# A change to a kernel

A Trainium2 kernel in raw Bass. Each change is traced through the code before it is run; then its result is given, and at the end why.

## The inputs

From the reference program:

~~~python
D_MODEL = 1024
BATCH = 1
SEQ = 512
DEPTH = 2
PLE_DIM = 256
HEAD_DIM = 64
SB_WIDTH = D_MODEL // 4
SB_HEADS = SB_WIDTH // HEAD_DIM
MLA_WIDTH = D_MODEL // 2
MLA_HEADS = MLA_WIDTH // HEAD_DIM
MLA_NOPE_DIM = 64
MLA_ROPE_DIM = 32
MLA_V_DIM = HEAD_DIM
MLA_Q_RANK = 384
MLA_KV_RANK = 256
CONV_WIDTH = D_MODEL // 4
CONV_K = 3
MIX_WIDTH = SB_WIDTH + MLA_WIDTH + CONV_WIDTH
IN_SIZES = (SB_WIDTH, SB_WIDTH, SB_WIDTH,
            MLA_Q_RANK, MLA_KV_RANK, MLA_ROPE_DIM,
            CONV_WIDTH, CONV_WIDTH, CONV_WIDTH)
IN_WIDTH = sum(IN_SIZES)
D_FF = 2816
Q_BLOCK = 128
ROPE_BASE = 10000.0
EPS = 1e-6
NEG_INF = -1e30
N_HEADS_A = 12
N_KV_A = 4
IDX_HEADS = 8
IDX_DIM = 64
IDX_ROPE_DIM = 32
TOPK_MAX = 256
DIL_PATTERNS = ((128, 1), (512, 4), (2048, 16))
HEADS_PER_DIL = 4
N_MEM_HEADS = 4
MEM_TOKENS = 256
D_FF_2 = ((8 * D_MODEL // 3 + 255) // 256) * 256
BLK = 128
ROPE_THETA = 10000.0
NEG = -1e30
A_IN = sum(A_SIZES)
B_IN = sum(B_SIZES)
def setup_inputs(seed=0):
    out = dict(first_inputs(seed))
    for name, value in second_inputs(seed + 1).items():
        if name != "x":
            out[name + "_2"] = value
    return out
def setup_inputs(seed=0):
    import zlib
    import numpy as np
    out = dict(_drawn_inputs(seed))
    spreads = {}
    factors = {'g_mla_q': 6.565,
     'g_mla_kv': 4.512,
     'g_ple_pre': 3.488,
     'l0_norm_mix_2': 7.922,
     'l0_norm_mem_2': 8.0,
     'l0_norm_ffn_2': 7.766,
     'l1_norm_mix_2': 8.0,
     'l1_norm_mem_2': 22.373,
     'l1_norm_ffn_2': 21.551}
    for name, (base, spread) in spreads.items():
        noise = np.random.default_rng([zlib.crc32(name.encode()), seed]).standard_normal(out[name].shape)
        drawn = base * np.exp(spread * noise) if base else spread * noise
        out[name] = __import__('jax').numpy.asarray(drawn.astype(out[name].dtype))
    for name, factor in factors.items():
        out[name] = (out[name] * factor).astype(out[name].dtype)
    return out
~~~

## The kernel

This version passes the check below. Parts that the changes do not touch are left out, as marked.

~~~python
from contextlib import ExitStack, contextmanager
from dataclasses import dataclass
import numpy as np
import concourse.bass as bass
from concourse import mybir
P = 128
D, S, DEPTH = 1024, 512, 2
KD = D // P
QB = S // P
PLE = 256
HD = 64
FF = 2816
KF = FF // P
# ... lines 14 to 25 left out
TAKEN = -3e38
TILES = 8
DOWN = (8, 8, KF - 16)
PLAIN = 4
PAIRS = (KF - PLAIN) // 2
PRODUCTS = 7
HALF = S // 2
HALF_K = KD // 2
EARLY_M = 4
EARLY_PIECES = 12
UP_PIECES, DOWN_PIECES = 2 * PLAIN, EARLY_PIECES + 3 * (KD - EARLY_M)
FFN_PIECES = UP_PIECES + DOWN_PIECES
FFNS = 2 * DEPTH + 2
RING = 4
AHEAD = 8
IN_A, IN_DSA, IN_DIL = 18, 18, 20
LAYER_PIECES = 2 * FFN_PIECES + IN_A + MH + KD + 2 + KD
PIECES = DEPTH * LAYER_PIECES + (IN_DSA + 4 + KD + FFN_PIECES) + (IN_DIL + 4 + KD // 2 + FFN_PIECES)
V_POST1, V_POST2, V_PRE_MIX, V_POST_MIX, V_PRE2, V_PRE_PLE, V_POST_PLE, V_NEXT = range(0, 64, 8)
V_MQ, V_MKV, V_CONV = 64, 67, 69
V_PRE1 = V_CONV + 6
NV = V_PRE1 + 8
W_FFN0, W_MIX1, W_FFN1, W_FINAL, W_MEM0, W_MEM1, W_FIRST = range(0, 56, 8)
W_INV = 56
NW = W_INV + 3
C_ID, C_TRI, C_ONEN, C_PMLA, C_PFULL, C_PIDX = range(0, 6 * P, P)
# ... lines 52 to 57 left out
ALU, ACT, AX = mybir.AluOpType, mybir.ActivationFunctionType, mybir.AxisListType
# ... lines 59 to 73 left out
        for i, per in self.loops:
# ... lines 75 to 77 left out
    def full(self, s, k=1):
        self.items[s.name] = self.items.get(s.name, 0) + k
        return self._value(s) + self.credit.get(s.name, 0)
# ... lines 81 to 83 left out
    def now(self, s):
        return self._value(s) + self.credit.get(s.name, 0)
    @contextmanager
    def loop(self, n):
        self.calls += 1
        key = (str(self.e.engine), self.calls)
        self.e.nop(nofuse=True)
        with self.e.Fori(0, n) as i:
            before = dict(self.items)
            self.loops.append((i, self.trips.get(key, {})))
            yield i
            self.loops.pop()
        per = {s: v - before.get(s, 0) for s, v in self.items.items()}
        self.trips[key] = per
        for s, v in per.items():
            self.items[s] = before.get(s, 0) + n * v
def program(nc, A, trips):
# ... lines 101 to 107 left out
    def sb(name, shape, dt=F32, offset=None):
        n = int(np.prod(shape[1:])) * (2 if dt == BF16 else 4)
        o = region(-(-n // 32) * 32) if offset is None else offset
        return nc.alloc_sbuf_tensor_at(name, list(shape), dt, offset=o)
    KB = 1024
    X = sb("X", [P, KD, S])
    HHo, HLo = region(16 * KB), region(16 * KB)
    HH = sb("HH", [P, KD, S], F32R, offset=HHo)
    HL = sb("HL", [P, KD, S], F32R, offset=HLo)
# ... lines 117 to 127 left out
    Y = sb("Y", [P, KD, S], offset=Yo)
# ... lines 129 to 133 left out
    VALL = sb("VALL", [P, DEPTH * NV + NW])
    VL = sb("VL", [P, NV])
    tabM = sb("tabM", [P, 2, S])
# ... lines 137 to 140 left out
    WIT = sb("WIT", [P, QB, IDXH], offset=RYo)
    ar = region(88 * KB)
    slot_at += [ar + 72 * KB, ar + 80 * KB, ar + 28 * KB, ar + 36 * KB, ar + 64 * KB, SQo, Yo + 8 * KB]
    raw = [sb(f"raw{j}", [P, TILES * P], offset=o) for j, o in enumerate(slot_at)]
    WL = [sb(f"WL{j}", [P, TILES * P], F32R, offset=o) for j, o in enumerate(slot_at)]
    WH = [sb(f"WH{j}", [P, TILES * P], F32R, offset=o + 4 * KB) for j, o in enumerate(slot_at)]
    HID = sb("HID", [P, KF, S], offset=ar)
    HIDL = sb("HIDL", [P, KF, S], F32R, offset=ar)
    HIDH = sb("HIDH", [P, KF, S], F32R, offset=ar + KF * 2 * KB)
    BF = sb("BF", [P, KD, S], offset=ar + 8 * KB)
    sum_at = [ar + 48 * KB, ar + 56 * KB, ar + 72 * KB, ar + 80 * KB]
    TF = [sb(f"TF{i}", [P, HALF_K, HALF], offset=o) for i, o in enumerate(sum_at)]
    TL = [sb(f"TL{i}", [P, HALF_K, HALF], F32R, offset=o) for i, o in enumerate(sum_at)]
    TH = [sb(f"TH{i}", [P, HALF_K, HALF], F32R, offset=o + 4 * KB) for i, o in enumerate(sum_at)]
    DS = RY
    PROJ = sb("PROJ", [P, 20, S], offset=ar)
# ... lines 157 to 168 left out
    VMEM = {"dsa": sb("VMEMa", [P, MB, 4 * HD], offset=ar + 80 * KB), "dil": sb("VMEMb", [P, MB, 4 * HD], offset=ar + 48 * KB)}
    exch = sb("exch", [P, NE], offset=ar + 44 * KB)
    ST = sb("ST", [P, 2, 2, 4 * QB], offset=ar + 44 * KB + 1088)
    XT = sb("XT", [P, 2, 2, 4 * QB], offset=ar + 44 * KB + 1344)
    XD = sb("XD", [P, 2, 2, 4 * QB], offset=ar + 44 * KB + 1600)
    XM = sb("XM", [P, 2, QB, 2 * 4 * QB], offset=ar + 44 * KB + 1856)
# ... lines 175 to 181 stand in the diff
    PRAW = sb("PRAW", [P, 2, S], offset=HLo + 8 * KB)
# ... lines 183 to 186 left out
    PRT = {"mla": sb("PRTa", [P, 4 * S], offset=SQo)}
    PRT["dsa"] = PRT["dil"] = PRT["mem_dil"] = sb("PRTb", [P, 8 * S], offset=HHo)
# ... lines 189 to 191 left out
    POSI = sb("POSI", [P, S], I32, offset=HLo)
    POSF = sb("POSF", [P, S], offset=HLo + 2 * KB)
    ARG = sb("ARG", [P, 2, S], offset=HLo + 4 * KB)
    newF = sb("newF", [P, 2, S], offset=HHo)
    newI = sb("newI", [P, 2, S], offset=HHo + 4 * KB)
    PA, PB, PC, PD = (ctx.enter_context(nc.psum_tensor(f"ps{x}", [P, 2, S], F32)) for x in "ABCD")
# ... lines 198 to 200 left out
    def sem(name, start=0):
        credit[name] = start
        return ctx.enter_context(nc.semaphore(name))
    landed = [sem(f"w_landed{j}") for j in range(RING + 4)]
# ... lines 205 to 210 stand in the diff
    piece_used = sem("piece_used", AHEAD)
# ... lines 212 to 214 left out
    vec_ok = sem("vec_ok")
# ... lines 216 to 225 left out
    gs_ready, sg_ready, hidh_ready, hid_ready = map(sem, ("gs_ready", "sg_ready", "hidh_ready", "hid_ready"))
    gu_free = sem("gu_free")
# ... lines 228 to 249 left out
    pos_in, tab_saved = sem("pos_in"), sem("tab_saved")
# ... lines 251 to 254 left out
    W_AT = DEPTH * NV
    w_col = lambda c: VALL[:, W_AT + c:W_AT + c + 1]
    v_col = lambda c: VL[:, c:c + 1]
    C_CONV, C_SQ, C_SK, C_SV, C_CQ, C_KR = 0, 8, 10, 12, 14, 19
# ... lines 259 to 376 left out
        if which in ("mem_dsa", "mem_dil"):
# ... lines 378 to 385 left out
    quads = lambda bank: bank.rearrange("p (a n) -> p a n", a=2)
# ... lines 387 to 392 stand in the diff
    em_bank = lambda m: (PA if m < 2 else PB)[:, m % 2]
# ... lines 394 to 407 left out
    @block.sync
# ... lines 409 to 418 stand in the diff
                load(turn % RING, lag)
                turn += 1
        def rounds(pieces):
            with n.loop(pieces // RING):
                ring(RING)
# ... lines 424 to 430 left out
        def ffn(normed=True):
            nonlocal turn
            slots = part_slots(normed)
# ... lines 434 to 457 left out
            with n.loop(PAIRS - 1):
# ... lines 459 to 468 left out
                sp.wait_ge(part_used, n.full(part_used))
                part(a2, v, 0, a2_in)
                n.full(part_used, 2)
# ... lines 472 to 480 stand in the diff
            rounds(8)
            rounds(MH)
# ... lines 483 to 496 left out
    def _(pool):
# ... lines 498 to 500 left out
        turn = 0
# ... lines 502 to 507 left out
        def ring(pieces, tiles=TILES):
            nonlocal turn
            for _ in range(pieces):
                split(turn % RING, tiles)
                turn += 1
# ... lines 513 to 521 stand in the diff
            n.full(hl_ready, 2)
            split(RING, TILES)
# ... lines 524 to 526 left out
        def sums(slots, first):
# ... lines 528 to 541 left out
            pool.tensor_tensor(raw[slots[5]][:], raw[slots[2]][:], raw[slots[3]][:], ALU.add).then_inc(sum_ready, 1)
            n.full(sum_ready)
            pool.wait_ge(a2_in, n.full(a2_in, 16))
# ... lines 545 to 550 stand in the diff
# ... lines 551 to 565 left out
            sums(slots, True)
# ... lines 567 to 577 stand in the diff
            rounds(12)
            rounds(MH, KQ + KKV)
# ... lines 580 to 601 left out
    def _(pe):
# ... lines 603 to 683 left out
        def product(i, slots, out, start, hi, lo):
# ... lines 685 to 687 left out
            for half in range(2):
                o = out[:, tokens_of(half)]
                for k in range(HALF_K):
                    w = slice((half * HALF_K + k) * P, (half * HALF_K + k + 1) * P)
                    pe.matmul(o, WH[slot][:, w], hi[:, k], start=start and half == 0 and k == 0, stop=False, skip_group_check=True)
# ... lines 693 to 711 stand in the diff
            slots = part_slots(normed)
# ... lines 713 to 723 left out
            else:
# ... lines 725 to 730 left out
                pe.wait_ge(gu_free, n.room(gu_free))
                whole(gate_bank(3), SPARE)
# ... lines 733 to 740 stand in the diff
                for p in range(2):
                    pe.wait_ge(quad_done, n.full(quad_done, 4))
                    pair(p, slots)
            pe.wait_ge(quad_done, n.full(quad_done, 4))
            pair(0, slots)
            hid = n.now(hid_ready)
# ... lines 747 to 753 stand in the diff
                    for m in range(EARLY_M):
                        w = slice((j * EARLY_M + m) * P, (j * EARLY_M + m + 1) * P)
# ... lines 756 to 760 left out
            for m in range(KD):
                room = n.room(out_free) if normed else n.full(x_ready) - 2
                if m < EARLY_M:
                    continue
# ... lines 765 to 771 stand in the diff
            made, taken_before = n.now(em_done), n.now(pj_done)
# ... lines 773 to 944 left out
        def rotate(ropes, first=0):
# ... lines 946 to 1008 left out
        def attend(which, last_sums=None):
# ... lines 1010 to 1083 left out
        def heads_piece(which, slot, out, first_tile=0, done=piece_used):
# ... lines 1085 to 1093 left out
        def out_projection(which, normed=True):
# ... lines 1095 to 1188 left out
        for layer in range(DEPTH):
# ... lines 1190 to 1203 left out
        for kind in ("dsa", "dil"):
# ... lines 1205 to 1229 left out
    def _(act):
        n = Counts(act, credit, trips)
        def load(dst, src, s):
            act.dma_start(dst, src).then_inc(s, 16)
# ... lines 1234 to 1246 left out
        def rstd(src, out, size, ready, extra=0.0, w=S):
            act.activation(out[:, 0:w], src[:, 0:w], ACT.Ln, scale=-1.0 / size, bias=epsc[:, 0:1]).then_inc(act_step, 1)
            act.wait_ge(act_step, n.full(act_step))
            act.activation(out[:, 0:w], out[:, 0:w], ACT.Exp, scale=-0.5, bias=0.0 if not extra else lnsc[:, 0:1]).then_inc(ready, 1)
        def embed(m):
# ... lines 1252 to 1265 stand in the diff
                n.full(qs_taken)
            act.wait_ge(xms_ready, n.full(xms_ready))
            rstd(MS_X, RS, D, rs_ready)
        def input_norm(gain):
            for k in range(KD):
# ... lines 1271 to 1274 left out
                act.activation(x_bank(k), X[:, k], ACT.Copy).then_inc(x_held, 1)
# ... lines 1276 to 1298 stand in the diff
                act.wait_ge(gs_ready, n.full(gs_ready))
                act.activation(GS[:, j], GS[:, j], ACT.Silu).then_inc(sg_ready, 1)
            def high(i):
                landing = (a_in, None, None, b_in, ac_in, None, d_in)[i]
                if landing is None:
                    act.wait_ge(sum_ready, n.full(sum_ready))
                else:
                    act.wait_ge(landing, n.full(landing, 16))
                act.activation(WH[slots[i]][:], DX if i == 6 else raw[slots[i]][:], ACT.Copy).then_inc(part_hi, 1)
# ... lines 1308 to 1349 stand in the diff
                for p in range(2):
                    pair(p)
            pair(0, last=True)
# ... lines 1353 to 1362 stand in the diff
            if layer is not None:
                act.nop(nofuse=True)
                load(PRAW[:], A["p"][bass.ds(layer, 1)].rearrange("a p c n -> p (a c) n"), p_in)
                act.wait_ge(p_in, n.full(p_in, 16))
                act.activation(PH[:], PRAW[:], ACT.Copy).then_inc(p_ready, 1)
# ... lines 1368 to 1374 stand in the diff
                tab = tabs[i // 2][:, i % 2]
                act.wait_ge(tab_arg, n.full(tab_arg))
                act.activation(tab, tab, ACT.Sin).then_inc(tab_ok, 1)
                n.full(tab_ok)
            tables_for(LOG_EXP)
            if len(tabs) > 1:
# ... lines 1381 to 1394 stand in the diff
                    act.wait_ge(piece_used, n.full(piece_used, EARLY_PIECES))
                bank = PC[:, m % 2] if early_bank is None else early_bank(m)
                squares_room(m)
                act.nop(nofuse=True)
                act.activation(SQ[:, m % 2], bank, ACT.Square).then_inc(ysq_ready, 1)
                act.activation(Y[:, m], bank, ACT.Copy).then_inc(out_free, 1)
# ... lines 1401 to 1471 left out
        def attend(which):
# ... lines 1473 to 1497 left out
            for j in range(len(pairs) + late + weighed_late):
# ... lines 1499 to 1508 left out
                if group is not None:
                    act.wait_ge(pv_done, used_base + finished)
                    out, bank = heads_out(OH, PD[:, group % 2], which, group)
                    act.activation(out, bank, ACT.Copy).then_inc(oh_ready, 1)
# ... lines 1513 to 1515 left out
# ... lines 1516 to 1522 stand in the diff
# ... lines 1523 to 1529 left out
# ... lines 1530 to 1537 stand in the diff
            for m in range(KD + 1):
# ... lines 1539 to 1542 left out
                if m > 0:
# ... lines 1544 to 1546 left out
                    act.nop(nofuse=True)
# ... lines 1548 to 1554 stand in the diff
            n.full(pj_done, pieces + 4)
# ... lines 1556 to 1560 left out
            def memory_high(k):
                gain = w_col((W_MEM0 if kind == "dsa" else W_MEM1) + k)
# ... lines 1563 to 1585 left out
            else:
                dil_exponentials()
# ... lines 1588 to 1596 stand in the diff
# ... lines 1597 to 1601 left out
        def step(ins):
            ins.then_inc(dve_step, 1)
            dve.wait_ge(dve_step, n.full(dve_step))
# ... lines 1605 to 1609 left out
        def residual(post, gain):
            dve.wait_ge(ry_ready, n.full(ry_ready))
            for k in range(KD):
                if k > 0:
                    dve.wait_ge(x_ready, n.now(x_ready))
                dve.scalar_tensor_tensor(out=MS_X, in0=Y[:, k], scalar=v_col(post + k), in1=MS_Y,
                                         op0=ALU.mult, op1=ALU.mult).then_inc(dve_step, 1)
                n.full(dve_step)
                if k > 0:
                    low_part(k - 1, gain)
                dve.wait_ge(dve_step, n.now(dve_step))
                dve.tensor_tensor(X[:, k], X[:, k], MS_X, ALU.add).then_inc(x_ready, 1)
                n.full(x_ready)
                if k in (5, 7):
                    add_pair_of_squares(k - 3, 4 if k == 5 else 2)
            low_part(KD - 1, gain)
            add_pair_of_squares(6, 2)
            dve.wait_ge(dve_step, n.now(dve_step))
            dve.tensor_tensor(Y[:, 0], Y[:, 0], Y[:, 1], ALU.add).then_inc(xsum_ready, 1)
# ... lines 1629 to 1633 left out
        def sum_squares():
            dve.wait_ge(xs_ready, n.full(xs_ready, KD))
# ... lines 1636 to 1642 stand in the diff
# ... lines 1643 to 1645 left out
                ins = dve.tensor_tensor(Y[:, 0], Y[:, 0], x_square(k), ALU.add)
# ... lines 1647 to 1649 left out
                else:
                    ins.then_inc(xsum_ready, 1)
            def low_and_square(k):
                if gain is not None:
# ... lines 1654 to 1659 stand in the diff
                elif per[m % 2]:
                    dve.wait_ge(piece_used, n.full(piece_used, per[m % 2]))
# ... lines 1662 to 1673 left out
        def ffn(normed=True, embedding=False):
            dve.wait_ge(rs_ready, n.full(rs_ready))
# ... lines 1676 to 1690 stand in the diff
                    dve.wait_ge(sum_ready, n.full(sum_ready, 2 if i == 0 else 1))
                dve.tensor_tensor(WL[slots[i]][:], DX if i == 6 else raw[slots[i]][:], WH[slots[i]][:], ALU.subtract).then_inc(part_lo, 1)
            def scale(bank, half, sign):
# ... lines 1694 to 1706 left out
            def pair(p, at, prev=None, last=False):
                b0, b1, b2, b3 = pair_banks(p)
                near_at, far_at = bass.ds(at, 1), bass.ds(at + PAIRS, 1)
                finish = last_quad(p + 1, bass.ds(at + PAIRS - 1, 1)) if prev is not None else None
                low(2)
# ... lines 1712 to 1720 stand in the diff
                dve.wait_ge(part_used, n.full(part_used))
                dve.wait_ge(seeded, n.full(seeded, 2))
                n.full(seeded)
                dve.tensor_tensor(b1, b2, DS[:], ALU.add).then_inc(left_read, 1)
                dve.wait_ge(left_read, n.full(left_read))
# ... lines 1726 to 1763 stand in the diff
                for p in range(2):
# ... lines 1765 to 1788 stand in the diff
# ... lines 1789 to 1842 left out
        def low_of(src, c, which="mla"):
# ... lines 1844 to 1864 left out
        def turn(ropes, bank=None, first=0):
# ... lines 1866 to 1877 left out
        def attend(which, steps=None):
# ... lines 1879 to 1982 left out
            dve.scalar_tensor_tensor(out=PROJ[:, m], in0=mix_bank(p) if kind == "dsa" or p < 2 else PA[:, p % 2],
                                     scalar=HD ** -0.5 if m in QUERIES[kind] else 1.0, in1=RS[:],
                                     op0=ALU.mult, op1=ALU.mult).then_inc(pj_done, 1)
            n.full(pj_done)
        def memory_low(kind, some=range(KD)):
            for k in some:
                dve.wait_ge(ch_ready, n.full(ch_ready))
                dve.scalar_tensor_tensor(out=NL[:, k], in0=NRAW[:, k], scalar=w_col((W_MEM0 if kind == "dsa" else W_MEM1) + k),
                                         in1=NH[:, k], op0=ALU.mult, op1=ALU.subtract).then_inc(cl_ready, 1)
# ... lines 1992 to 2030 left out
        def angle(inv, tab, t):
            x, y = ARG[:, 0], ARG[:, 1]
            quarter, shift = ((0.25, np.pi / 2), (0.0, 0.0))[t]
            step(dve.tensor_scalar(x, POSF[:], w_col(W_INV + inv), None, ALU.mult))
            step(dve.tensor_scalar(y, x, 1.0 / TWO_PI, quarter, ALU.mult, ALU.add))
            step(dve.tensor_scalar(y, y, ROUND, None, ALU.add))
            step(dve.tensor_scalar(y, y, ROUND, None, ALU.subtract))
            for part in (PI_A, PI_B, PI_C):
                step(dve.scalar_tensor_tensor(out=x, in0=y, scalar=-part, in1=x, op0=ALU.mult, op1=ALU.add))
            step(dve.tensor_scalar(x, x, float(shift), 3.14159250, ALU.add, ALU.min))
            dve.tensor_scalar(tab[:, t], x, -3.14159250, None, ALU.max).then_inc(tab_arg, 1)
            dve.wait_ge(tab_arg, n.full(tab_arg))
# ... lines 2043 to 2053 left out
        for ins in (dve.memset(lnsc[:], float(np.log(MQ ** -0.5))),
                    dve.tensor_copy(mb[:], MRAW[:]), dve.tensor_copy(identb[:], ident)):
            ins.then_inc(dve_step, 1)
            n.full(dve_step)
        dve.wait_ge(dve_step, n.now(dve_step))
        with n.loop(DEPTH) as layer:
            dve.wait_ge(hl_ready, n.now(hl_ready))
            dve.nop(nofuse=True)
            dve.tensor_scalar(VL[:, 0:16], VALL[:, bass.ds(layer * NV, 16)], 0.5, None, ALU.mult)
            dve.tensor_scalar(VL[:, 16:], VALL[:, bass.ds(layer * NV + 16, NV - 16)], 1.0, None, ALU.mult).then_inc(vec_ok, 1)
            dve.wait_ge(vec_ok, n.full(vec_ok))
# ... lines 2065 to 2098 left out
        for kind in ("dsa", "dil"):
# ... lines 2100 to 2139 left out
            else:
# ... lines 2141 to 2160 left out
                dil_peaks()
# ... lines 2162 to 2169 stand in the diff
                                     op0=ALU.mult, op1=ALU.mult).then_inc(yb_ready, 1)
def constants():
# ... lines 2172 to 2176 left out
    inv = np.zeros((P, 3), np.float32)
# ... lines 2178 to 2209 left out
    def ffn(gate, up, down):
        nonlocal ffns
        for m in range(PLAIN):
            put(tiles(gate, m))
            put(tiles(up, m))
        for p in range(PAIRS):
            m = PLAIN + p
            for j, (block, k) in enumerate(((m, 0), (m + PAIRS, 0), (m + PAIRS, HALF_K), (m, HALF_K))):
                for half, w in enumerate((gate, up)):
                    pairs[ffns, p, j, :, half * HALF_K:(half + 1) * HALF_K] = tiles(w, block)[:, k:k + HALF_K]
        ffns += 1
        early = [tiles(down, m) for m in range(EARLY_M)]
        for ks in [(0,)] + [(k, k + 1) for k in range(1, KF - 1, 2)] + [(KF - 1,)]:
            put(*[t[:, k:k + 1] for k in ks for t in early])
        for m in range(EARLY_M, KD):
            t = tiles(down, m)
            for q in range(3):
                put(t[:, 8 * q:8 * q + DOWN[q]])
# ... lines 2228 to 2254 left out
    cols = np.concatenate([np.arange(h * HD, (h + 1) * HD) for h in order])
# ... lines 2256 to 2285 left out
def vectors(a, inv):
    cols = lambda g: np.asarray(g).reshape(-1, P).T
    out = []
    for l in range(DEPTH):
        nxt = a["g_ffn1_pre"][l + 1] if l + 1 < DEPTH else a["l0_norm_mix_2"]
        out += [cols(a[k][l]) for k in ("g_ffn1_post", "g_ffn2_post", "g_mix_pre", "g_mix_post", "g_ffn2_pre", "g_ple_pre", "g_ple_post")]
        out += [cols(nxt), cols(a["g_mla_q"][l]), cols(a["g_mla_kv"][l])]
        out += [cols(a["w_conv"][l, k]) for k in range(3)]
        out += [cols(a["g_ffn1_pre"][l])]
    out += [cols(a[k]) for k in ("l0_norm_ffn_2", "l1_norm_mix_2", "l1_norm_ffn_2", "final_norm_2", "l0_norm_mem_2", "l1_norm_mem_2")]
    out += [cols(a["g_ffn1_pre"][0]), inv]
    return np.ascontiguousarray(np.concatenate(out, 1))
def lay_out(a):
    chunks = lambda x: np.ascontiguousarray(x.T.reshape(-1, P, x.shape[0]).transpose(1, 0, 2))
    cf, inv, masks, exch = constants()
# ... lines 2301 to 2306 left out
def build(nc, arrays, trips):
    A = {k: nc.dram_tensor(f"in_{k}", v.shape, mybir.dt.from_np(v.dtype), kind="ExternalInput").ap() for k, v in arrays.items()}
    A["out"] = nc.dram_tensor("out_0", (KD, P, S), F32, kind="ExternalOutput").ap()
# ... lines 2310 to 2321 left out
~~~

## The check

Each version is built for the chip and then run in the instruction-level simulator with its race detector on. The run must end, and the outputs must be finite and agree with the reference within bounds. A version can fail by a data race, a semaphore race, a deadlock, NaN or inf, wrong values, a read of memory that it has not written, or a refusal by the build. The simulator fills memory that was never written with NaN and refuses most reads of bytes that still belong to an earlier tile. The race detector takes semaphore waits and drains, with what follows from them, as order. Queue order serves between TensorE's matmuls and transposes, except in the row-tile case below; on another engine it does not order a compute instruction's write after an earlier compute instruction's read, whatever the distance. It also counts as data races, when nothing orders them, two engines on one PSUM bank and 32-partition quadrant, reads included; two matmuls from different row tiles of one tiling mode into one bank and quadrant; and two Pool instructions in which different Q7 cores both read or both write the same 16 partitions, the cores being counted from each operand's start partition. A wait on an engine's compute instruction covers its earlier compute instructions. Most reads of SBUF or PSUM bytes last written under another tensor's name are refused, padding included.

## Change 1, to the kernel above

~~~diff
--- before.py
+++ after.py
@@ -175,7 +175,8 @@
     XN = sb("XN", [P, 2, 4 * QB], offset=ar + 44 * KB + 2880)
     XF = sb("XF", [P, 2, 4 * QB], offset=ar + 44 * KB + 3008)
     OH = {"dsa": sb("OHa", [P, KD, S], F32R, offset=ar + 56 * KB), "dil": sb("OHb", [P, KD // 2, S], F32R, offset=ar + 56 * KB), "mla": HH}
-    OL = {"dsa": sb("OLa", [P, KD, S], F32R, offset=ar + 16 * KB), "dil": sb("OLb", [P, KD // 2, S], F32R, offset=ar + 64 * KB), "mla": HL}
+    OL = {"dil": sb("OLb", [P, KD // 2, S], F32R, offset=ar + 64 * KB), "mla": HL}
+    OL["dsa"] = sb("OLa", [P, KD, S], F32R, offset=ar + 24 * KB)
     OH["mem_dil"], OL["mem_dil"] = OH["dil"], OL["dil"]
     PH = sb("PH", [P, 2, S], F32R, offset=HHo + 12 * KB)
     PL = sb("PL", [P, 2, S], F32R, offset=HLo + 12 * KB)
@@ -205,6 +206,8 @@
     a_in, c_in, b_in, a2_in, d_in, ac_in = map(sem, ("a_in", "c_in", "b_in", "a2_in", "d_in", "ac_in"))
     sum_ready, part_hi, part_lo, part_used = map(sem, ("sum_ready", "part_hi", "part_lo", "part_used"))
     seeded, left_read, quad_scaled, quad_silu, quad_done = map(sem, ("seeded", "left_read", "quad_scaled", "quad_silu", "quad_done"))
+    down_in = [sem(f"down_in{j}") for j in range(RING)]
+    down_hi, down_lo = sem("down_hi"), sem("down_lo")
     bf_ready, tf_ready, th_ready, tl_ready = map(sem, ("bf_ready", "tf_ready", "th_ready", "tl_ready"))
     w_hi = sem("w_hi")
     w_split = sem("w_split")
@@ -387,6 +390,8 @@
     tokens_of = lambda half: slice(half * HALF, (half + 1) * HALF)
     GQ = [Y[:, i // 2, tokens_of(i % 2)] for i in range(4)]
     down_bank = lambda m: (PA, PB)[m // 2][:, m % 2] if m < EARLY_M else PC[:, m % 2]
+    DOWN_TILES = [EARLY_M] + [TILES] * (EARLY_PIECES - 2) + [EARLY_M] + list(DOWN) * (KD - EARLY_M)
+    DOWN_AHEAD = {0: EARLY_PIECES + RING, 4: EARLY_PIECES + 7, 5: EARLY_PIECES + 10, 6: DOWN_PIECES}
     EARLY_K = [(0,)] + [(k, k + 1) for k in range(1, KF - 1, 2)] + [(KF - 1,)]
     pair_index = Tally("pair_index")
     x_bank = lambda k: (PC, PD)[k % 4 // 2][:, k % 2]
@@ -409,10 +414,10 @@
     def _(sp):
         n = Counts(sp, credit, trips)
         turn = 0
-        def load(j, lag):
+        def load(j, lag, into=landed):
             v = n.room(piece_used)
             sp.wait_ge(piece_used, v + (AHEAD - lag))
-            sp.dma_start(raw[j][:], A["w"][bass.ds(v - 1, 1)].rearrange("a p n -> p (a n)")).then_inc(landed[j], 16)
+            sp.dma_start(raw[j][:], A["w"][bass.ds(v - 1, 1)].rearrange("a p n -> p (a n)")).then_inc(into[j], 16)
         def ring(pieces, lag=RING):
             nonlocal turn
             for _ in range(pieces):
@@ -472,9 +477,12 @@
             n.full(part_lo, PRODUCTS)
             sp.wait_ge(part_used, n.full(part_used, 4))
             turn = 0
-            ring(RING)
+            for j in range(RING):
+                load(j, RING, down_in)
             n.full(part_used, 3)
-            rounds(DOWN_PIECES - RING)
+            with n.loop(DOWN_PIECES // RING - 1):
+                for j in range(RING):
+                    load(j, RING, down_in)
         with n.loop(DEPTH):
             ffn()
             border()
@@ -513,9 +521,6 @@
         def rounds(pieces, tiles=TILES):
             with n.loop(pieces // RING):
                 ring(RING, tiles)
-        def nonlocal_turn(to):
-            nonlocal turn
-            turn = to
         def border():
             ring(RING)
             pool.wait_ge(hl_ready, n.full(hl_ready, 6))
@@ -545,6 +550,7 @@
             add_to(slots[4], v, 1, ac_in)
             n.full(ac_in, 16)
         def ffn(normed=True):
+            nonlocal turn
             slots = part_slots(normed)
             if normed:
                 ring(RING)
@@ -567,11 +573,7 @@
             with n.loop(PAIRS - 1):
                 sums(slots, False)
             n.full(part_used, PRODUCTS)
-            nonlocal_turn(0)
-            for ks in EARLY_K:
-                ring(1, len(ks) * EARLY_M)
-            for q in range(DOWN_PIECES - EARLY_PIECES):
-                ring(1, DOWN[q % 3])
+            turn = 0
         with n.loop(DEPTH):
             ffn()
             border()
@@ -693,19 +695,26 @@
                     pe.matmul(o, WL[slot][:, w], hi[:, k], start=False, stop=False, skip_group_check=True)
                     mm = pe.matmul(o, WH[slot][:, w], lo[:, k], start=False, stop=half == 1 and k == HALF_K - 1, skip_group_check=True)
             mm.then_inc(part_used, 1)
-        def pair(p, slots):
+        def pair(p, slots, first=False):
+            def sums_split():
+                if first:
+                    pe.wait_ge(tl_ready, n.full(tl_ready))
             b0, b1, b2, b3 = pair_banks(p)
             near, far = slice(0, HALF_K), slice(HALF_K, KD)
             t0, t1 = tokens_of(0), tokens_of(1)
             product(0, slots, b0, True, HH[:, near, t0], HL[:, near, t0])
+            sums_split()
             product(1, slots, b1, True, TH[0], TL[0])
             pe.wait_ge(seeded, n.full(seeded))
+            sums_split()
             product(2, slots, b2, False, TH[1], TL[1])
             product(3, slots, b0, False, HH[:, far, t0], HL[:, far, t0])
             pe.wait_ge(seeded, n.full(seeded, 2))
+            sums_split()
             product(4, slots, b2, False, TH[2], TL[2])
             product(5, slots, b3, False, HH[:, far, t1], HL[:, far, t1])
             pe.wait_ge(left_read, n.full(left_read))
+            sums_split()
             product(6, slots, b2, False, TH[3], TL[3])
         def ffn(normed=True, first=False):
             nonlocal taken
@@ -733,8 +742,7 @@
                 whole(up_bank(3), SPARE + 1)
             taken = 0
             pe.wait_ge(gu_free, n.room(gu_free, 2))
-            pe.wait_ge(tl_ready, n.full(tl_ready, 4))
-            pair(0, slots)
+            pair(0, slots, first=True)
             pe.wait_ge(gu_free, n.room(gu_free))
             pair(1, slots)
             with n.loop((PAIRS - 3) // 2):
@@ -747,7 +755,7 @@
             n.full(hid_ready, KF)
             pe.wait_ge(quad_done, n.full(quad_done, 4))
             for ks in EARLY_K:
-                pe.wait_ge(w_split, n.full(w_split))
+                pe.wait_ge(down_lo, n.full(down_lo))
                 slot = next_slot()
                 for j, k in enumerate(ks):
                     pe.wait_ge(hid_ready, hid + k + 1)
@@ -765,7 +773,7 @@
                 if m >= EARLY_M + 2:
                     pe.wait_ge(out_free if normed else x_ready, room)
                 for q, tiles in enumerate(DOWN):
-                    pe.wait_ge(w_split, n.full(w_split))
+                    pe.wait_ge(down_lo, n.full(down_lo))
                     piece(next_slot(), down_bank(m), HIDH[:, 8 * q:], HIDL[:, 8 * q:], tiles, q == 0, q == 2)
         def embed_and_gates():
             held = (next_slot(), next_slot())
@@ -1252,14 +1260,20 @@
             done = piece_used if m % 4 == 3 else part_done
             act.wait_ge(done, n.full(done))
             act.activation(PROJ[:, m], em_bank(m), ACT.Copy).then_inc(em_done, 1)
-        def pre_norm(gain, embedding=False, plain=False):
+        def full(k, gain):
+            act.activation(BF[:, k], X[:, k], ACT.Copy, scale=gain(k)).then_inc(bf_ready, 1)
+        def pre_norm(gain, embedding=False, plain=False, before_ffn=False, down_high=None):
             for k in range(KD):
+                if down_high is not None and k in DOWN_AHEAD:
+                    down_high(DOWN_AHEAD[k])
                 act.wait_ge(x_ready, n.full(x_ready))
                 if gain is not None:
                     act.activation(HH[:, k], X[:, k], ACT.Copy, scale=gain(k)).then_inc(hh_ready, 1)
                 if plain and 3 <= k:
                     act.wait_ge(qs_taken, n.full(qs_taken))
                 act.activation(x_square(k) if plain else Y[:, k], X[:, k], ACT.Square).then_inc(xs_ready, 1)
+                if before_ffn:
+                    full(k, gain)
                 if embedding and k + 2 < KD:
                     embed(k + 2)
             if plain:
@@ -1276,23 +1290,25 @@
                 act.activation(HH[:, k], X[:, k], ACT.Copy, scale=gain(k)).then_inc(hh_ready, 1)
             for k in range(KD):
                 act.activation(Y[:, k], X[:, k], ACT.Square).then_inc(xs_ready, 1)
+            for k in range(KD):
+                full(k, gain)
             act.wait_ge(xms_ready, n.full(xms_ready))
             rstd(MS_X, RS, D, rs_ready)
-        def residual(gain, embedding=False):
+        def residual(gain, embedding=False, before_ffn=False):
             act.wait_ge(ms_ready, n.full(ms_ready))
             rstd(MS_Y, MS_Y, D, ry_ready)
             if embedding:
                 act.wait_ge(tab_saved, n.full(tab_saved, 32))
                 embed(0)
                 embed(1)
-            pre_norm(gain, embedding=embedding)
+            pre_norm(gain, embedding=embedding, before_ffn=before_ffn)
         def squares(chunks, bank, size, out, extra=0.0, w=S):
             for k, c in enumerate(chunks):
                 act.wait_ge(sq_used, n.room(sq_used))
                 act.activation(SQ[:, k % 2, 0:w], c, ACT.Square).then_inc(sq_ready, 1)
             act.wait_ge(sq_used, n.now(sq_used))
             rstd(bank, out, size, rc_ready, extra, w)
-        def ffn(gain, normed=True, layer=None):
+        def ffn(normed=True, layer=None):
             tables_for(ACT.Silu)
             slots = part_slots(normed)
             def silu(j):
@@ -1308,42 +1324,61 @@
             def quad_gate(i, bank):
                 act.wait_ge(quad_scaled, n.full(quad_scaled))
                 act.activation(GQ[i], bank[:, 0:HALF], ACT.Silu).then_inc(quad_silu, 1)
-            def hidden_high(t):
-                act.activation(HIDH[:, t], HID[:, t], ACT.Copy).then_inc(hidh_ready, 1)
+            hidden_made = down_made = 0
+            def hidden_high(to):
+                nonlocal hidden_made
+                for t in range(hidden_made, to):
+                    if t == 12:
+                        act.wait_ge(quad_done, n.now(quad_done))
+                    act.activation(HIDH[:, t], HID[:, t], ACT.Copy).then_inc(hidh_ready, 1)
+                hidden_made = max(hidden_made, to)
+            def down_high(to):
+                nonlocal down_made
+                for q in range(down_made, to):
+                    j, w = q % RING, DOWN_TILES[q] * P
+                    act.wait_ge(down_in[j], n.full(down_in[j], 16))
+                    act.activation(WH[j][:, 0:w], raw[j][:, 0:w], ACT.Copy).then_inc(down_hi, 1)
+                down_made = to
+            def sums_high(i, made):
+                act.wait_ge(tf_ready, n.now(tf_ready) + made)
+                act.activation(TH[i][:], TF[i][:], ACT.Copy).then_inc(th_ready, 1)
             def pair(p, first=False, last=False):
                 b0, b1, b2, b3 = pair_banks(p)
                 if not first:
                     quad_gate(3, pair_banks(p + 1)[2])
                 high(6)
+                if first:
+                    silu(1)
                 high(3)
                 act.wait_ge(part_used, n.full(part_used))
                 act.activation(b2, b0, ACT.Copy).then_inc(seeded, 1)
+                if first:
+                    sums_high(2, 4)
                 high(4)
                 act.wait_ge(part_used, n.full(part_used))
                 act.activation(DS[:], b1, ACT.Copy).then_inc(seeded, 1)
                 high(5)
+                if first:
+                    sums_high(3, 4)
+                    n.full(tf_ready, 4)
                 act.wait_ge(part_used, n.full(part_used))
                 act.activation(b3, b2, ACT.Copy).then_inc(seeded, 1)
                 n.full(part_used, 4)
                 for i in range(3):
+                    if last and i > 0:
+                        down_high(i)
                     quad_gate(i, (b0, b1, b3)[i])
                     if last:
-                        hidden_high(2 * i)
-                        hidden_high(2 * i + 1)
+                        hidden_high(2 * i + 2)
                     else:
                         high(i)
             silu(0)
-            for k in range(KD):
-                act.activation(BF[:, k], X[:, k], ACT.Copy, scale=gain(k)).then_inc(bf_ready, 1)
-            for i in (0, 2, 1, 3):
-                act.wait_ge(tf_ready, n.full(tf_ready))
-                act.activation(TH[i][:], TF[i][:], ACT.Copy).then_inc(th_ready, 1)
+            sums_high(0, 1)
             silu(1)
+            sums_high(1, 3)
             silu(0)
-            high(0)
-            high(1)
-            silu(1)
-            high(2)
+            for i in range(3):
+                high(i)
             pair(0, first=True)
             pair(1)
             with n.loop((PAIRS - 3) // 2):
@@ -1353,10 +1388,9 @@
             quad_gate(3, pair_banks(0)[2])
             n.full(quad_done, 4 * PAIRS)
             act.wait_ge(quad_done, n.now(quad_done) - 4)
-            for t in range(6, KF):
-                if t == 12:
-                    act.wait_ge(quad_done, n.now(quad_done))
-                hidden_high(t)
+            for q in range(2, EARLY_PIECES):
+                hidden_high(min(KF, 2 * q + 6))
+                down_high(q + 1)
             tables_for(LOG_EXP)
             if normed:
                 load(POSI[:], A["pos" if layer is None else "pos2"], pos_in)
@@ -1368,7 +1402,8 @@
             n.full(piece_used, UP_PIECES)
             if not normed:
                 n.full(piece_used, DOWN_PIECES)
-                return
+                return down_high
+            down_high(EARLY_PIECES + RING)
             tabs = (tabM,) if layer is None else (newF, newI)
             tables_for(ACT.Sin)
             for i in range(2 * len(tabs)):
@@ -1381,14 +1416,16 @@
                 act.wait_ge(tab_ok, n.now(tab_ok))
                 for k, tab in zip("FI", tabs):
                     load(saved[k], tab[:], tab_saved)
-            outputs(3, down_bank)
+            outputs(3, down_bank, down_high)
         def squares_room(m):
             if m == 2 or m >= 4:
                 act.wait_ge(yss_step, n.full(yss_step))
             if m == KD - 1:
                 n.full(yss_step)
-        def outputs(pieces, early_bank=None):
+        def outputs(pieces, early_bank=None, down_high=None):
             for m in range(KD):
+                if down_high is not None and m in DOWN_AHEAD:
+                    down_high(DOWN_AHEAD[m])
                 if early_bank is None or m >= EARLY_M:
                     act.wait_ge(piece_used, n.full(piece_used, pieces))
                 elif m == 0:
@@ -1516,7 +1553,7 @@
         input_norm(lambda k: w_col(W_FIRST + k))
         for layer in range(DEPTH):
             act.wait_ge(vec_ok, n.full(vec_ok))
-            ffn(lambda k: v_col(V_PRE1 + k))
+            ffn()
             residual(lambda k: v_col(V_PRE_MIX + k))
             n.full(piece_used, IN_A)
             act.wait_ge(pj_done, n.full(pj_done, 6))
@@ -1530,8 +1567,8 @@
             n.full(piece_used, MH)
             attend("mla")
             outputs(1)
-            residual(lambda k: v_col(V_PRE2 + k))
-            ffn(lambda k: v_col(V_PRE2 + k), layer=layer)
+            residual(lambda k: v_col(V_PRE2 + k), before_ffn=True)
+            ffn(layer=layer)
             residual(lambda k: v_col(V_PRE_PLE + k), embedding=True)
             n.full(piece_used, KD)
             tables_for(ACT.Sigmoid)
@@ -1548,7 +1585,7 @@
                     act.activation(gate_square(m - 1), Y[:, m - 1], ACT.Square).then_inc(ysq_ready, 1)
             n.full(yss_step)
             tables_for(LOG_EXP)
-            residual(lambda k: v_col(V_NEXT + k))
+            residual(lambda k: v_col(V_NEXT + k), before_ffn=layer + 1 < DEPTH)
         for kind in ("dsa", "dil"):
             pieces = IN_DSA if kind == "dsa" else IN_DIL
             n.full(piece_used, pieces + 4)
@@ -1588,9 +1625,9 @@
                 attend("mem_dil")
                 dil_weigh()
             n.full(piece_used, KD if kind == "dsa" else KD // 2)
-            pre_norm(lambda k: w_col((W_FFN0 if kind == "dsa" else W_FFN1) + k), plain=True)
-            ffn(lambda k: w_col((W_FFN0 if kind == "dsa" else W_FFN1) + k), False)
-            pre_norm((lambda k: w_col(W_MIX1 + k)) if kind == "dsa" else None, plain=True)
+            pre_norm(lambda k: w_col((W_FFN0 if kind == "dsa" else W_FFN1) + k), plain=True, before_ffn=True)
+            down_high = ffn(False)
+            pre_norm((lambda k: w_col(W_MIX1 + k)) if kind == "dsa" else None, plain=True, down_high=down_high)
     @block.vector
     def _(dve):
         n = Counts(dve, credit, trips)
@@ -1636,7 +1673,7 @@
             step(dve.tensor_tensor(Y[:, 0:4], Y[:, 0:4], Y[:, 4:8], ALU.add))
             step(dve.tensor_tensor(Y[:, 0:2], Y[:, 0:2], Y[:, 2:4], ALU.add))
             dve.tensor_tensor(Y[:, 0], Y[:, 0], Y[:, 1], ALU.add).then_inc(xsum_ready, 1)
-        def plain_residual(per, gain, early_bank=None):
+        def plain_residual(per, gain, early_bank=None, down_low=None):
             def sum_square(k):
                 dve.wait_ge(xs_ready, n.full(xs_ready))
                 if k == 0:
@@ -1654,6 +1691,8 @@
                     low_part(k, gain)
                 sum_square(k)
             for m in range(KD):
+                if down_low is not None and m in DOWN_AHEAD:
+                    down_low(DOWN_AHEAD[m])
                 if early_bank is not None and m < EARLY_M:
                     if m == 0:
                         dve.wait_ge(piece_used, n.full(piece_used, EARLY_PIECES))
@@ -1676,15 +1715,30 @@
             slots = part_slots(normed)
             near, far = slice(0, HALF_K), slice(HALF_K, KD)
             t0, t1 = tokens_of(0), tokens_of(1)
-            def hidden(m):
+            def hidden_scaled(m):
                 j = m % 2
                 dve.wait_ge(piece_used, n.full(piece_used))
                 dve.tensor_tensor(GS[:, j], gate_bank(m), RS[:], ALU.mult).then_inc(gs_ready, 1)
                 dve.wait_ge(piece_used, n.full(piece_used))
                 dve.tensor_tensor(HID[:, m], up_bank(m), RS[:], ALU.mult).then_inc(gu_free, 1)
-                dve.wait_ge(gu_free, n.full(gu_free))
+                n.full(gu_free)
+            def hidden(m):
+                j = m % 2
+                dve.wait_ge(gu_free, n.now(gu_free))
                 dve.wait_ge(sg_ready, n.full(sg_ready))
                 dve.tensor_tensor(HID[:, m], HID[:, m], GS[:, j], ALU.mult)
+            def token_sum(i, a, b, sign=None):
+                if sign is None:
+                    ins = dve.tensor_tensor(TF[i][:], a, b, ALU.subtract)
+                else:
+                    dve.wait_ge(tf_ready, n.now(tf_ready))
+                    ins = dve.scalar_tensor_tensor(out=TF[i][:], in0=a, scalar=sign, in1=b, op0=ALU.mult, op1=ALU.subtract)
+                ins.then_inc(tf_ready, 1)
+                n.full(tf_ready)
+            def sums_low(i):
+                dve.wait_ge(tf_ready, n.now(tf_ready))
+                dve.wait_ge(th_ready, n.full(th_ready))
+                dve.tensor_tensor(TL[i][:], TF[i][:], TH[i][:], ALU.subtract).then_inc(tl_ready, 1)
             def low(i):
                 dve.wait_ge(part_hi, n.full(part_hi))
                 if i in (0, 2):
@@ -1712,9 +1766,17 @@
                 low(6)
                 if finish is not None:
                     finish()
-                low(3)
-                low(4)
-                low(5)
+                    low(3)
+                    low(4)
+                    low(5)
+                else:
+                    hidden_scaled(3)
+                    hidden(3)
+                    low(3)
+                    sums_low(2)
+                    low(4)
+                    sums_low(3)
+                    low(5)
                 dve.wait_ge(part_used, n.full(part_used, 4))
                 scale(b0, 0, 1.0)
                 weigh(0, b0, near_at, 0)
@@ -1726,38 +1788,44 @@
                 scale(b1, 1, -1.0)
                 hidden_low(2) if last else low(0)
                 weigh(1, b1, far_at, 1)
+                if last:
+                    down_low(1)
                 dve.wait_ge(part_used, n.full(part_used))
                 step(dve.tensor_tensor(b3, b3, DS[:], ALU.add))
                 scale(b3, 1, 1.0)
-                hidden_low(2) if last else low(1)
+                hidden_low(4) if last else low(1)
                 weigh(2, b3, near_at, 1)
-            made = 0
-            def hidden_low(count):
-                nonlocal made
-                for t in range(made, made + count):
+                if last:
+                    down_low(2)
+            hidden_made = down_made = 0
+            def hidden_low(to):
+                nonlocal hidden_made
+                for t in range(hidden_made, to):
                     dve.wait_ge(hidh_ready, n.full(hidh_ready))
                     dve.tensor_tensor(HIDL[:, t], HID[:, t], HIDH[:, t], ALU.subtract).then_inc(hid_ready, 1)
-                made += count
+                hidden_made = max(hidden_made, to)
+            def down_low(to):
+                nonlocal down_made
+                for q in range(down_made, to):
+                    j, w = q % RING, DOWN_TILES[q] * P
+                    dve.wait_ge(down_hi, n.full(down_hi))
+                    dve.tensor_tensor(WL[j][:, 0:w], raw[j][:, 0:w], WH[j][:, 0:w], ALU.subtract).then_inc(down_lo, 1)
+                down_made = to
+            hidden_scaled(0)
+            dve.wait_ge(bf_ready, n.full(bf_ready, KD))
+            token_sum(0, BF[:, near, t0], BF[:, near, t1])
             hidden(0)
-            dve.wait_ge(bf_ready, n.full(bf_ready, KD))
-            for i, a, b, sign in ((0, BF[:, near, t0], BF[:, near, t1], None), (2, BF[:, far, t1], BF[:, near, t1], None),
-                                  (1, TF[2][:], BF[:, near, t0], -1.0), (3, TF[1][:], BF[:, far, t0], -1.0)):
-                if sign is None:
-                    ins = dve.tensor_tensor(TF[i][:], a, b, ALU.subtract)
-                else:
-                    dve.wait_ge(tf_ready, n.now(tf_ready))
-                    ins = dve.scalar_tensor_tensor(out=TF[i][:], in0=a, scalar=sign, in1=b, op0=ALU.mult, op1=ALU.subtract)
-                ins.then_inc(tf_ready, 1)
-                n.full(tf_ready)
+            token_sum(2, BF[:, far, t1], BF[:, near, t1])
+            hidden_scaled(1)
+            token_sum(1, TF[2][:], BF[:, near, t0], -1.0)
             hidden(1)
-            dve.wait_ge(tf_ready, n.now(tf_ready))
-            for i in (0, 2, 1, 3):
-                dve.wait_ge(th_ready, n.full(th_ready))
-                dve.tensor_tensor(TL[i][:], TF[i][:], TH[i][:], ALU.subtract).then_inc(tl_ready, 1)
+            sums_low(0)
+            hidden_scaled(2)
+            low(0)
             hidden(2)
-            low(0)
             low(1)
-            hidden(3)
+            token_sum(3, TF[1][:], BF[:, far, t0], -1.0)
+            sums_low(1)
             pair(0, PLAIN)
             pair(1, PLAIN + 1, 0)
             with n.loop((PAIRS - 3) // 2) as i:
@@ -1765,24 +1833,30 @@
                     pair(p, 2 * i + PLAIN + 2 + p, 0)
             pair(0, PLAIN + PAIRS - 1, 0, last=True)
             finish = last_quad(0, slice(KF - 1, KF))
-            hidden_low(2)
+            hidden_low(6)
             finish()
-            hidden_low(KF - 6)
+            for q in range(2, EARLY_PIECES):
+                hidden_low(min(KF, 2 * q + 4))
+                down_low(q + 1)
             if embedding:
                 dve.wait_ge(p_ready, n.full(p_ready))
                 dve.tensor_tensor(PL[:], PRAW[:], PH[:], ALU.subtract).then_inc(p_ready, 1)
                 n.full(p_ready)
-            if normed:
-                n.full(piece_used, DOWN_PIECES)
-                dve.wait_ge(pos_in, n.full(pos_in, 16))
-                dve.nop(nofuse=True)
-                step(dve.tensor_copy(POSF[:], POSI[:]))
-                for inv, tab in ((1, newF), (2, newI)) if embedding else ((0, tabM),):
-                    angle(inv, tab, 0)
-                    angle(inv, tab, 1)
-                outputs()
-        def outputs():
+            if not normed:
+                return down_low
+            n.full(piece_used, DOWN_PIECES)
+            dve.wait_ge(pos_in, n.full(pos_in, 16))
+            dve.nop(nofuse=True)
+            step(dve.tensor_copy(POSF[:], POSI[:]))
+            for i, (inv, tab) in enumerate(((1, newF), (2, newI)) if embedding else ((0, tabM),)):
+                for t in range(2):
+                    angle(inv, tab, t)
+                    down_low(EARLY_PIECES + 2 * i + t + 1)
+            outputs(down_low)
+        def outputs(down_low=None):
             for m in range(1, KD - 1):
+                if down_low is not None and (m == 1 or m in DOWN_AHEAD):
+                    down_low(DOWN_AHEAD[0 if m == 1 else m])
                 add_squares(m)
             n.full(ysq_ready)
         def project_mix():
@@ -2162,8 +2236,8 @@
                 attend("mem_dil")
                 dil_rest()
             plain_residual((1, 1) if kind == "dsa" else (0, 1), lambda k: w_col((W_FFN0 if kind == "dsa" else W_FFN1) + k))
-            ffn(False)
-            plain_residual((3, 3), (lambda k: w_col(W_MIX1 + k)) if kind == "dsa" else None, down_bank)
+            down_low = ffn(False)
+            plain_residual((3, 3), (lambda k: w_col(W_MIX1 + k)) if kind == "dsa" else None, down_bank, down_low)
         dve.wait_ge(rs_ready, n.full(rs_ready))
         for k in range(KD):
             dve.scalar_tensor_tensor(out=Y[:, k], in0=X[:, k], scalar=w_col(W_FINAL + k), in1=RS[:],
~~~

### Trace

1. Hunks in order.
 - `OL["dsa"]` moves from ar+16 KB to ar+24 KB.
 - New semaphores `down_in[0..3]`, `down_hi`, `down_lo`, with tables `DOWN_TILES` and `DOWN_AHEAD`.
 - SP sends the 24 down pieces to `down_in`.
 - Pool drops its down splits and sets `turn = 0`.
 - PE waits on `down_lo`, and takes `tl_ready` one at a time in the first pair.
 - ACT: `full(k, gain)` writes `BF` inside `pre_norm`, `input_norm` and `residual`. `ffn` loses its gain. ACT also makes the high parts of the down pieces and interleaves `TH`.
 - ACT callers: V_PRE2 and V_NEXT residuals, and both plain pre-norms, pass `before_ffn`.
 - DVE: `hidden` is split in two, `token_sum`, `sums_low` and `down_low` are added, and `outputs` and `plain_residual` gain down calls.

2. `OL["dsa"]` is 8 x 512 x 4 = 16 KB, so it now covers ar+24..40. `BF` covers ar+8..24. Can the early `BF` writes hit `OL` while PE still projects? The ranges touch only at 24 KB, and `OH["dsa"]` is at 56..72, so that is clear. The new range covers PROJ rows 12..19 and 4 KB of the slot at ar+36. Which rows dsa still reads, and when that slot is first loaded, stand in lines left out.

3. Down piece counts: DOWN_PIECES = 12 + 3*4 = 24. SP issues 4, then 24/4 - 1 = 5 rounds of 4, giving 24. `DOWN_TILES` has 1 + 10 + 1 + 12 = 24 entries. PE waits on `down_lo` 12 + 12 times. ACT and DVE both end at `DOWN_AHEAD[6]` = 24. The counts agree.

4. Can `DOWN_AHEAD` deadlock? At m=4, `down_high(19)` needs pieces 16..18 landed, hence pieces 12..14 used. Those are PE's m=4 products, which need no output room. At m=5, reaching 22 needs 15..17 used, again without room. At m=6, reaching 24 needs 18 and 19 used; these are m=6 products whose room comes from an already released m=4. The first call reaches 16, which needs 8..11 used. Their hidden parts precede in `hidden_low(min(KF, 2*q+4))`: q=11 gives 22 = KF. No cycle appears.

5. Is a slot overwritten too early? SP waits on `piece_used` before the load, ACT waits for `down_in[j]`, and DVE waits on `down_hi` before reading `raw[j]`. PE's completed use is therefore ordered before the new WH and WL through the DMA completion. Each slot has one load in flight and waits for a full 16, so the Trainium skill's DMA page on shared completion counts raises no mixing here.

6. First pair. DVE produces tf in order 0, 2, 1, 3. ACT waits for tf counts 1, 3, 4, 4 before TH[0..3], then advances its count by 4. DVE makes TL[0], TL[1], TL[2], TL[3] in index order, and PE takes one per product 1, 2, 4, 6. ACT puts `high(5)` before `sums_high(3)`, while DVE does `sums_low(3)` before `low(5)`. Neither blocks the other, and product 3 needs only `low(3)`. This chain runs.

7. GS reuse on DVE: `hidden(0)` reads GS[:, 0] without an increment, and `hidden_scaled(2)` overwrites it. Queue order would not order that write. Between them `token_sum(1)` increments `tf_ready` after `hidden(0)`, and `sums_low(0)` waits for it, which covers the read. For GS[:, 1], `token_sum(3)` follows `hidden(1)` and `sums_low(1)` waits. Both reuses are ordered.

8. BF against HID rows 4..11: `weigh`, from pair 0 on, overwrites bytes that the `token_sum` calls read. `sums_low(3)` waits on `tf_ready` before the first `weigh`, so this closes.

9. `bf_ready` totals: input_norm 8, layer 0 PRE2 8, layer 0 V_NEXT 8, layer 1 PRE2 8, dsa 8, dil 8. That is six FFNs, each with `n.full(bf_ready, KD)`. The gain values also match: V_NEXT of layer 0 is `g_ffn1_pre[1]`, equal to V_PRE1 of layer 1.

10. Who else touches those gain bytes? In layer 0's last residual, ACT's order for k=7 is: HH from `v_col(V_NEXT + 7)` with `hh_ready`, then the square with `xs_ready`, then `full(7, gain)`, which reads VL column 56 + 7 = 63 and increments only `bf_ready`. In the old code the BF activations ran inside `ffn`, after ACT's wait on `vec_ok`, and read the new layer's V_PRE1 columns.

11. DVE reloads VL at the top of trip 1: `dve.wait_ge(hl_ready, n.now(hl_ready))`, then `dve.tensor_scalar(VL[:, 16:], ...)`, which writes column 63. Does the `hl_ready` wait cover ACT's read? `hl_ready` is DVE's low part, which must follow `hh_ready` for k=7. That covers the HH read only; `full(7)` comes two activations later on ACT.

12. Could the squares cover it? `add_pair_of_squares(6, 2)` presumably waits on all eight `xs_ready`. The eighth is raised by the k=7 square, which covers `full(6)` and earlier but not `full(7)`. DVE's last act in `residual` raises `xsum_ready` without waiting for what follows. The waits on `rs_ready` and `bf_ready`, which would cover it, are in DVE's `ffn`, after the VL writes. ACT's wait on `vec_ok` comes after its read and orders nothing backwards. Lines 2065 to 2098 are left out; a wait on `rs_ready` there would double-count the one in `ffn`.

13. Real timing: when the k=7 square completes, ACT starts the 512-column `full(7)` while DVE has its remaining small adds. The write may well come later, but nothing makes it so. Off TensorE the detector takes only waits and drains, with what follows from them, as order between engine instructions, so the pair is unordered on any schedule. The skill's overview likewise has engines run in parallel, synchronised only by semaphores.

14. Other new BF writes: the PRE2 residual reads VL before the layer's second FFN, and DVE's following `ffn` waits on `bf_ready` before the next reload, so it is ordered. `input_norm` and the plain norms read VALL columns through `w_col`, which are not rewritten. Layer 1's V_NEXT residual passes False. Only the layer 0 to layer 1 boundary is exposed.

15. Weighing: counts, down-slot reuse and the first-pair chain hold. The OL move keeps an unseen remainder. The VL column 63 read on ACT against DVE's reload has no ordering wait in the printed lines, and it is met at the second layer, before dsa. The forecast is a data race.

Verdict before the run: it fails with a data race (chance of passing: 14 in 100).

### Result

The version failed with a data race.

~~~text
RaceCondition: Single-core race (core 0)
WRITE(VL_63) without proper synchronization with prior op READ(VL_63) which is Activation instruction #727, but this WRITE is only synchronized with Activation instructions through #726.
Prior Instruction I-19965 : ACT Activation out=[dt.float32@BF_105_set+3584:[[4096, 128], [1, 512]]] in=[dt.float32@X_49_set+3584:[[4096, 128], [1, 512]], 0, dt.float32@VL_63_set+63:[[83, 128], [1, 1]], 0] func=ActivationFunctionType.Copy  update:S[bf_ready]++1
Current Instruction I-22511 : DVE TensorScalarPtr out=[dt.float32@VL_63_set+16:[[83, 128], [1, 67]]] in=[dt.float32@VALL_62_set:R[DVE_tmp_22516][[225, 128], [1, 67]], 1] op0=AluOpType.mult reverse0=False op1=AluOpType.bypass reverse1=False apply_transpose=False is_tensor_scalar_addr=False is_scalar_tensor_tensor=False is_tensor_tensor_scan=False negate_second_output=False  update:S[vec_ok]++1
~~~

## Trying a fix

Steps 10 to 12 found this. ACT #727 is `full(7, gain)` reading VL column 63; DVE's synchronization reaches only #726, so its second VL reload is unordered. The reload must wait for all eight new `bf_ready` increments without counting them twice.

~~~diff
--- before.py
+++ after.py
@@ -2133,4 +2133,5 @@
         with n.loop(DEPTH) as layer:
             dve.wait_ge(hl_ready, n.now(hl_ready))
+            dve.wait_ge(bf_ready, n.now(bf_ready) + KD)
             dve.nop(nofuse=True)
             dve.tensor_scalar(VL[:, 0:16], VALL[:, bass.ds(layer * NV, 16)], 0.5, None, ALU.mult)
~~~

The new target is the one `ffn` later claims, so the totals stay unchanged. In trip 0 the eight increments come from `input_norm` before ACT waits on `vec_ok`; in trip 1 they come from the V_NEXT residual, so no cycle appears. The reload then follows `full(7)`. The main remaining risk is a second fault in dsa, where `OL["dsa"]` now covers part of the slot at ar+36 KB and its use rests on left-out lines. Chance of passing: 66 in 100.

The patched version passed the check.

The run confirms that waiting for the eight `bf_ready` increments closes the race and that no other fault shows in the simulator, dsa included; the patched version was not run on a chip. It cures the fault and keeps the whole change. It gives up only the freedom of DVE's `VL` reload to start before ACT's last `full(k, gain)`, in trip 0 after `input_norm` as well.

## Why change 1 failed

By the check, a write needs waits or a drain that cover the earlier read; a wait on the square before it does not. Before the change, ACT made BF in `ffn` after `vec_ok`, and DVE's `bf_ready` wait there preceded the next reload. The Trainium skill's architecture overview calls unsynchronised access by two engines a real hazard, so a chip is exposed too; how often it would bite is not run.

The trace in hindsight. Steps 10 to 12 decided it, and the message confirms the column, the activation and the reload they named.

Step 12 is false in "a wait on `rs_ready` there would double-count the one in `ffn`": a wait built on `n.now(...)` advances no count, and the repair's `n.now(bf_ready) + KD` has that form. The same step guessed at `add_pair_of_squares` ("presumably") and argued over left-out lines; the message settles that nothing there covered the read.

Step 2 lists only "4 KB of the slot at ar+36"; ar+24..40 KB also covers the whole slot at ar+28..36 KB. The patched version keeps this `OL` move, so it did no harm in the simulator.

Step 1's "both plain pre-norms" is wrong for the printed calls: of the two, the first alone passes `before_ffn`, once for each kind.

To carry over. When a read of a reloaded buffer is moved earlier, across the reload that used to precede it, check that the read is ordered before the next reload: by a wait on a semaphore raised by that read or by a later compute instruction of its engine, directly or through a chain of waits, or by a drain. A wait on a neighbouring earlier instruction does not cover it.
